# A change to a kernel

A Trainium2 kernel in raw Bass. Each change is traced through the code before it is run; then its result is given, and at the end why.

## The inputs

From the reference program:

~~~python
D_MODEL = 1024
BATCH = 1
SEQ = 256
DEPTH = 2
HEAD_DIM = 64
N_HEADS = D_MODEL // HEAD_DIM
N_HEADS_DIL = (3 * N_HEADS) // 4
N_HEADS_FOX = N_HEADS - N_HEADS_DIL
D_DIL = N_HEADS_DIL * HEAD_DIM
D_FOX = N_HEADS_FOX * HEAD_DIM
D_MIX = D_DIL + D_FOX
D_PROJ = 3 * D_DIL + 3 * D_FOX + N_HEADS_FOX
DILATED_PATTERNS = ((128, 1), (512, 4), (2048, 16))
BLOCK = 128
ROPE_THETA = 10000.0
N_EXPERTS = 16
N_GROUPS = 4
EXPERTS_PER_GROUP = N_EXPERTS // N_GROUPS
TOP_K = 2
D_FF_EXPERT = D_MODEL
DEEPNORM_ALPHA = (2.0 * DEPTH) ** 0.25
DEEPNORM_BETA = (8.0 * DEPTH) ** -0.25
LN_EPS = 1e-5
RMS_EPS = 1e-6
kernel_name = 'hymba_longnet_fox_grouped_moe_deepnorm'
_drawn_inputs = setup_inputs
def setup_inputs(seed: int = 0) -> dict:
    key = jax.random.key(seed)
    ks = jax.random.split(key, 16)
    f32 = jnp.float32
    def nrm(k, shape, scale):
        return jax.random.normal(k, shape, f32) * scale
    x = jax.random.normal(ks[0], (BATCH, SEQ, D_MODEL), f32)
    col_scale = jnp.concatenate([
        jnp.ones((2 * D_DIL,), f32), jnp.full((D_DIL,), DEEPNORM_BETA, f32),
        jnp.ones((2 * D_FOX,), f32), jnp.full((D_FOX,), DEEPNORM_BETA, f32),
        jnp.ones((N_HEADS_FOX,), f32)])
    w_in = nrm(ks[1], (DEPTH, D_MODEL, D_PROJ), D_MODEL ** -0.5) * col_scale
    b_forget = 3.0 + nrm(ks[2], (DEPTH, N_HEADS_FOX), 0.5)
    g_dil = 1.0 + nrm(ks[3], (DEPTH, D_DIL), 0.02)
    g_fox = 1.0 + nrm(ks[4], (DEPTH, D_FOX), 0.02)
    w_out = nrm(ks[5], (DEPTH, D_MIX, D_MODEL), D_MIX ** -0.5 * DEEPNORM_BETA)
    ln1_g = 1.0 + nrm(ks[6], (DEPTH, D_MODEL), 0.02)
    ln1_b = nrm(ks[7], (DEPTH, D_MODEL), 0.02)
    w_router = nrm(ks[8], (D_MODEL, N_EXPERTS), D_MODEL ** -0.5)
    b_router = nrm(ks[9], (N_EXPERTS,), 0.01)
    w_gate = nrm(ks[10], (DEPTH, N_EXPERTS, D_MODEL, D_FF_EXPERT), D_MODEL ** -0.5)
    w_up = nrm(ks[11], (DEPTH, N_EXPERTS, D_MODEL, D_FF_EXPERT), D_MODEL ** -0.5)
    w_down = nrm(ks[12], (DEPTH, N_EXPERTS, D_FF_EXPERT, D_MODEL), D_FF_EXPERT ** -0.5 * DEEPNORM_BETA)
    ln2_g = 1.0 + nrm(ks[13], (DEPTH, D_MODEL), 0.02)
    ln2_b = nrm(ks[14], (DEPTH, D_MODEL), 0.02)
    return {'x': x, 'w_in': w_in, 'b_forget': b_forget, 'g_dil': g_dil, 'g_fox': g_fox,
            'w_out': w_out, 'ln1_g': ln1_g, 'ln1_b': ln1_b, 'w_router': w_router,
            'b_router': b_router, 'w_gate': w_gate, 'w_up': w_up, 'w_down': w_down,
            'ln2_g': ln2_g, 'ln2_b': ln2_b}
def setup_inputs(seed=0):
    import zlib
    import numpy as np
    out = dict(_drawn_inputs(seed))
    spreads = {}
    factors = {'g_fox': 3.08, 'g_dil': 3.034}
    for name, (base, spread) in spreads.items():
        noise = np.random.default_rng([zlib.crc32(name.encode()), seed]).standard_normal(out[name].shape)
        drawn = base * np.exp(spread * noise) if base else spread * noise
        out[name] = __import__('jax').numpy.asarray(drawn.astype(out[name].dtype))
    for name, factor in factors.items():
        out[name] = (out[name] * factor).astype(out[name].dtype)
    return out
~~~

## The kernel

This version passes the check below. Parts that the changes do not touch are left out, as marked.

~~~python
from contextlib import ExitStack
import numpy as np
import concourse.bass as bass
from concourse import mybir
ALU = mybir.AluOpType
ACT = mybir.ActivationFunctionType
AX = mybir.AxisListType
F32 = mybir.dt.float32
I32 = mybir.dt.int32
P = 128
DEPTH, SEQ, D = 2, 256, 1024
HD = 64
N_DIL, N_FOX = 12, 4
HEADS = N_DIL + N_FOX
PAIRS = HEADS // 2
D_DIL, D_FOX = N_DIL * HD, N_FOX * HD
Q_DIL, K_DIL, V_DIL = 0, D_DIL, 2 * D_DIL
Q_FOX = 3 * D_DIL
K_FOX, V_FOX = Q_FOX + D_FOX, Q_FOX + 2 * D_FOX
ZF = V_FOX + D_FOX
TB = SEQ // P
KB = D // P
CH = 512
PAIRS_DIL = N_DIL // 2
UNITS = 2 * TB
QK_SLOT = (2, 3, 4, 6, 8, 9, 10, 11)
V_SLOT = ((0, 1), (5, 7))
NEXP, NGRP, EPG = 16, 4, 4
W = 64
T = 32
MOST = NEXP + (2 * SEQ - 1) // (P + 1)
ITEMS = MOST + 1
SLOTS = 16
AT_ONCE = 2
EVEN, UP, DOWN, ODD = 0, 4, 8, 12
TURNS = NEXP + 1
GATE_TURNS = NEXP // 2 + 1
ALPHA = (2.0 * DEPTH) ** 0.25
LN_EPS, RMS_EPS = 1e-5, 1e-6
INV_SCALE = 8.0
NEG = -1e30
SKEYS = P + SEQ
C_ID, C_AID = 0, P
C_TRI0 = 2 * P
C_MDIL = C_TRI0 + SEQ
C_MFOX = C_MDIL + SKEYS
C_COS = C_MFOX + SKEYS
C_SIN = C_COS + SEQ
C_ROT = C_SIN + SEQ
C_IOTA = C_ROT + P
C_PLACES = C_IOTA + SEQ
C_UP = C_PLACES + 4 * P
C_LO = C_UP + 8 * 16
C_L16 = C_LO + 8 * 16
C_ODD = C_L16 + NEXP * NEXP
C_END = C_ODD + NEXP
def constants():
# ... lines 58 to 68 left out
        at = b * P
# ... lines 70 to 84 left out
    t[:, C_UP:C_UP + 128] = np.tile((i4[None] > i4[:, None]).astype(np.float32).ravel(), 8)
    t[:, C_LO:C_LO + 128] = np.tile((i4[None] < i4[:, None]).astype(np.float32).ravel(), 8)
# ... lines 87 to 90 left out
def pair_cols(p):
    if p < PAIRS_DIL:
        return Q_DIL + p * P, K_DIL + p * P
    return Q_FOX + (p - PAIRS_DIL) * P, K_FOX + (p - PAIRS_DIL) * P
def slots_of(w, blocks):
    *lead, rows, cols = w.shape
    w = w.reshape(*lead, rows // (blocks * P), blocks, P, cols)
    return np.ascontiguousarray(np.moveaxis(w, -2, -3)).reshape(*lead, rows // (blocks * P), P, blocks * cols)
# ... lines 99 to 122 left out
def build(nc, x, w_in, w_out, w_gate, w_up, w_down, small, router, ln, consts, out):
    with ExitStack() as ctx:
        def sb(name, shape, dt=F32):
            return ctx.enter_context(nc.sbuf_tensor(name, shape, dt))
        def sem(name):
            return ctx.enter_context(nc.semaphore(name))
# ... lines 129 to 163 left out
        wr_sum = sb("wr_sum", [P, 2, NEXP])
        wr_tot = sb("wr_tot", [P, 2, NEXP])
        sel = sb("sel", [P, TB, NEXP])
        rank_tab = sb("rank_tab", [P, TB, NEXP])
        gate_tab = sb("gate_tab", [P, TB, NEXP])
        nsub = sb("nsub", [P, 2, NEXP])
        wide_shift = sb("wide_shift", [P, 1])
        wide = sb("wide", [P, NEXP + 1])
        kind_step = sb("kind_step", [P, 2, NEXP])
        itab = sb("itab", [P, 4, ITEMS])
        startf = sb("startf", [P, DEPTH + 1])
        start_i = sb("start_i", [P, DEPTH + 1], I32)
        n_i = sb("n_i", [P, DEPTH], I32)
        expert_i = sb("expert_i", [P, DEPTH * ITEMS], I32)
        kind_i = sb("kind_i", [P, DEPTH * ITEMS], I32)
        odd_i = sb("odd_i", [P, NEXP], I32)
        last_i = sb("last_i", [P, DEPTH * ITEMS], I32)
        v_tok = work[:, 0:2048].rearrange("p (t c) -> p t c", t=TB)
        raw = work[:, 0:2048].rearrange("p (t c) -> p t c", t=TB)
        oT = work[:, 2048:4096].rearrange("p (k s) -> p k s", k=KB)
        qk_raw = work[:, 4096:5120].rearrange("p (b s) -> p b s", b=2)
        turned_sin = work[:, 5120:5632]
        sq = work[:, 5632:6144].rearrange("p (b s) -> p b s", b=2)
        cum_by_head = work[0:N_FOX, 2048:3072].rearrange("p (f s) -> p f s", f=N_FOX)
        zflat = work[:]
        xg = zflat[:, 0:1024].rearrange("p (k s) -> p k s", k=KB)
        silu = zflat[:, 1024:2048]
        act = zflat[:, 2048:3072]
        act_t = zflat[:, 3072:4096]
# ... lines 193 to 196 left out
        lo = ctx.enter_context(nc.psum_tensor("lo", [P, 4, 512], F32))
        acc = ctx.enter_context(nc.psum_tensor("acc", [P, 4, 512], F32))
# ... lines 199 to 202 left out
        tri0 = cst[:, C_TRI0:C_TRI0 + SEQ]
        ones = cst[:, C_TRI0 + P:C_TRI0 + 2 * P]
# ... lines 205 to 212 left out
        h_ready = sem("h_ready")
# ... lines 214 to 253 left out
        sel_ready = sem("sel_ready")
        ranks_done = sem("ranks_done")
        counts_done = sem("counts_done")
        plan_ready = sem("plan_ready")
        dve_step = sem("dve_step")
        place_ready, gathered, xg_ready = sem("place_ready"), sem("gathered"), sem("xg_ready")
# ... lines 260 to 263 left out
        passed = sem("passed")
# ... lines 265 to 269 left out
        CONST_LOADS = 2
        SMALL = 16
        block = ctx.enter_context(nc.Block())
        @block.sync
        def _(sp):
            for s in range(SLOTS):
                sp.sem_inc(ring_free[s], 1)
            sp.sem_inc(proj_done, 1)
            def load_small(layer):
                sp.dma_start(params[:], small[bass.ds(layer, 1)].rearrange("l p n -> p (l n)")).then_inc(small_full, 16)
            sp.dma_start(cst[:, C_ID:C_ID + P], consts[:, C_ID:C_ID + P]).then_inc(ident_full, 16)
            sp.dma_start(h[:], x_v).then_inc(x_full, 16)
            def load_matrix(layer, m, expert, first, turn):
                for i in range(4 // AT_ONCE):
                    s = first + i * AT_ONCE
                    for free in ring_free[s:s + AT_ONCE]:
                        sp.wait_ge(free, turn)
                    src = expert_v[m][:, bass.ds(layer, 1), bass.ds(expert, 1), i, :]
                    sp.dma_start(ring[:, s:s + AT_ONCE, :].rearrange("p s n -> p (s n)"),
                                 src.rearrange("p l e f -> p (l e f)")).then_inc(ring_full[s], 16)
            with sp.Fori(0, DEPTH) as l:
                turn = sp.snap(l * TURNS + 1)
                gate_turn = sp.snap(l * GATE_TURNS + 1)
                for s in range(ODD):
                    if s == 2:
                        sp.wait_ge(proj_done, 2 * l + 1)
                        load_small(l)
                    if s == 4:
                        sp.sem_inc(passed, 1)
                        with sp.If(l < 1):
                            sp.dma_start(cst[:, P:C_END], consts[:, P:C_END]).then_inc(const_full, 16)
                            sp.dma_start(rparams[:], router).then_inc(const_full, 16)
                        sp.sem_inc(passed, 1)
                    sp.wait_ge(ring_free[s], gate_turn if s < UP else turn)
                    src = w_in_v[:, bass.ds(l, 1), s, :]
                    sp.dma_start(ring[:, s, :], src.rearrange("p l n -> p (l n)")).then_inc(ring_full[s], 16)
                for q in range(4):
                    sp.wait_ge(ring_free[ODD + q], gate_turn)
                    src = w_out_v[:, bass.ds(l, 1), q, :]
                    sp.dma_start(ring[:, ODD + q, :], src.rearrange("p l n -> p (l n)")).then_inc(ring_full[ODD + q], 16)
                load_matrix(l, 0, 0, EVEN, sp.snap(gate_turn + 1))
                load_matrix(l, 1, 0, UP, sp.snap(turn + 1))
                load_matrix(l, 2, 0, DOWN, sp.snap(turn + 1))
                load_matrix(l, 0, 1, ODD, sp.snap(gate_turn + 1))
                with sp.Fori(0, NEXP // 2 - 1) as j:
                    for i, first in ((1, EVEN), (2, ODD)):
                        load_matrix(l, 0, sp.snap(2 * j + i + 1), first, sp.snap(gate_turn + j + 2))
                        load_matrix(l, 1, sp.snap(2 * j + i), UP, sp.snap(turn + 2 * j + i + 1))
                        load_matrix(l, 2, sp.snap(2 * j + i), DOWN, sp.snap(turn + 2 * j + i + 1))
                load_matrix(l, 1, NEXP - 1, UP, sp.snap(turn + NEXP))
                load_matrix(l, 2, NEXP - 1, DOWN, sp.snap(turn + NEXP))
            sp.wait_ge(h_ready, 2 + 4 * DEPTH)
            sp.dma_start(out_v, h[:]).then_inc(out_full, 16)
            sp.wait_ge(out_full, 16)
        @block.gpsimd
        def _(pool):
            def load_norm(layer, which):
                for i in range(2):
                    v = ln[bass.ds(layer, 1), 2 * which + i]
                    pool.dma_start(ln_gb[:, i, :], v.rearrange("l d -> (l d)").partition_broadcast(P)).then_inc(ln_full, 16)
            with pool.Fori(0, DEPTH) as l:
                pool.wait_ge(h_ready, 4 * l + 2)
                pool.sem_inc(passed, 1)
                load_norm(l, 0)
                pool.wait_ge(h_ready, 4 * l + 4)
                pool.sem_inc(passed, 1)
                load_norm(l, 1)
        @block.tensor
        def _(pe):
            def turn_block(src, t, release=None):
                for b in range(2):
# ... lines 341 to 346 left out
                    mm.then_inc(turned, 1)
            def seed(t):
                for half in range(2):
                    nc.tensor.matmul(acc[:, 2 * t + half, :], alpha_ident, h[:, t, half * 512:(half + 1) * 512],
                                     start=True, stop=False, skip_group_check=True)
            def full_of(s, fulls):
                return fulls[2] if s % AT_ONCE else fulls[UP <= s < ODD]
# ... lines 354 to 385 left out
            def rotate(l, p, release):
# ... lines 387 to 393 left out
                nc.tensor.matmul(acc[:, 2, SEQ:2 * SEQ], rotate_by, qk_raw[:, p % 2, SEQ:2 * SEQ], start=False,
                                 stop=True, skip_group_check=True).then_inc(rot_done, 1)
            def scores(l, p):
                if p < PAIRS_DIL:
# ... lines 398 to 434 left out
            def sum_squares(g):
# ... lines 436 to 439 left out
                mm.then_inc(ssq_done, 1)
            def mix(l, t, ks, banks, first, last, fulls):
                for k in ks:
                    if t == 0 and k % 2 == 0:
                        pe.wait_ge(ring_full[ODD + k // 2], full_of(ODD + k // 2, fulls))
                    pe.wait_ge(o_copied, PAIRS * l + k + 1)
                    for half in range(2):
# ... lines 447 to 449 left out
                    if t == 1 and k in (1, 3):
                        mm.then_inc(ring_free[ODD + k // 2], 1)
                return mm
            def gather(ks, release=None):
                for k in ks:
                    for t in range(TB):
                        mm = nc.tensor.matmul(lo[:, 2 + k // 4, (k % 4) * P:(k % 4 + 1) * P],
                                              h[:, t, k * P:(k + 1) * P], place_t[:, t],
                                              start=(k % 4 == 0 and t == 0), stop=(t == 1), skip_group_check=True)
                        if release is not None and k == ks[0] and t == 0:
                            mm.then_inc(release, 1)
                    if k % 4 == 3:
                        mm.then_inc(gathered, 1)
# ... lines 463 to 468 left out
            def turn_gates():
                for t in range(TB):
                    mm = nc.tensor.transpose(lo[:, 3, t * P:(t + 1) * P], place_tg[:, t], ident)
                mm.then_inc(placeT_done, 1)
            def quarter(at, bank, lhsT, s, col, start, stop):
                return nc.tensor.matmul(lo[at * T:(at + 1) * T, bank, :], lhsT, ring[:, s, col:col + 512],
                                        start=start, stop=stop, skip_group_check=True)
            def tiny_gate_up(first, gate_full, full):
                for i in range(4):
                    if i % AT_ONCE == 0:
                        pe.wait_ge(ring_full[first + i], gate_full)
                        pe.wait_ge(ring_full[UP + i], full)
                    for kk in range(2):
                        k = 2 * i + kk
                        x_k, col, ends = xg[:, k, 0:T], kk * D, (k == 0, k == KB - 1)
                        quarter(2, 0, x_k, first + i, col, *ends)
                        gate = quarter(3, 0, x_k, first + i, col + 512, *ends)
                        up0 = quarter(0, 0, x_k, UP + i, col, *ends)
                        up1 = quarter(1, 0, x_k, UP + i, col + 512, *ends)
                    if i < 3:
                        gate.then_inc(ring_free[first + i], 1)
                        up1.then_inc(ring_free[UP + i], 1)
                    else:
                        gate.then_inc(gate_done, 1)
                        up0.then_inc(ring_free[first + 3], 1)
                        up1.then_inc(up_done, 1)
            def tiny_item(full, g, turn):
                pe.wait_ge(place_ready, turn + 1)
                gather(range(3), ring_free[UP + 3])
                pe.wait_ge(act_ready, g + 1)
                turn_gates()
                for b in range(4):
                    mm = nc.tensor.transpose(lo[:, 1, b * W:(b + 1) * W], act[0:W, b * P:(b + 1) * P], ident[0:W, 0:W])
                mm.then_inc(act_turned, 1)
                gather(range(3, 4))
                pe.wait_ge(act_t_ready, g + 1)
                for s in range(4):
                    if s % AT_ONCE == 0:
                        pe.wait_ge(ring_full[DOWN + s], full)
                    for half in range(2):
                        for kk in range(2):
                            f = 2 * s + kk
                            at = (f % 4) * W + (f // 4) * T
                            mm = quarter(2 * half + kk, 0, act_t[:, at:at + T], DOWN + s, kk * D + half * 512,
                                         s == 0, s == 3)
                    mm.then_inc(down_done if s == 3 else ring_free[DOWN + s], 1)
                pe.wait_ge(placeT_ready, g + 1)
                gather(range(4, KB), ring_free[DOWN + 3])
                scatter_halves(g)
            def scatter_halves(g):
# ... lines 519 to 524 left out
                mm.then_inc(scattered, 1)
            def narrow_gate(first, gate_full, full):
                for i in range(4):
                    if i % AT_ONCE == 0:
                        pe.wait_ge(ring_full[first + i], gate_full)
                    for kk in range(2):
                        k = 2 * i + kk
                        mm = halves(0, xg[:, k, 0:W], first + i, kk, k == 0, k == KB - 1)
                    mm.then_inc(gate_done if i == 3 else ring_free[first + i], 1)
                pe.wait_ge(ring_full[UP], full)
                halves(1, xg[:, 0, 0:W], UP, 0, True, False).then_inc(ring_free[first + 3], 1)
            def narrow_item(full, g, turn):
                for i in range(4):
                    if i >= 1 and i % AT_ONCE == 0:
                        pe.wait_ge(ring_full[UP + i], full)
                    for k in range(max(2 * i, 1), 2 * i + 2):
                        mm = halves(1, xg[:, k, 0:W], UP + i, k % 2, False, k == KB - 1)
                    mm.then_inc(up_done if i == 3 else ring_free[UP + i], 1)
                pe.wait_ge(place_ready, turn + 1)
                gather(range(3), ring_free[UP + 3])
                pe.wait_ge(act_ready, g + 1)
                for b in range(4):
                    mm = nc.tensor.transpose(lo[:, 1, b * P:(b + 1) * P], act[:, b * P:(b + 1) * P], ident)
                mm.then_inc(act_turned, 1)
                turn_gates()
                gather(range(3, 4))
                pe.wait_ge(act_t_ready, g + 1)
                for s in range(4):
                    if s % AT_ONCE == 0:
                        pe.wait_ge(ring_full[DOWN + s], full)
                    for kk in range(2):
                        f = 2 * s + kk
                        at = (f % 4) * P + (f // 4) * W
                        mm = halves(0, act_t[:, at:at + W], DOWN + s, kk, f == 0, f == KB - 1)
                    mm.then_inc(down_done if s == 3 else ring_free[DOWN + s], 1)
                pe.wait_ge(placeT_ready, g + 1)
                gather(range(4, KB), ring_free[DOWN + 3])
                scatter_halves(g)
            def wide_product(bank, lhsT, s, kk, start, stop):
# ... lines 564 to 567 left out
                return mm
            def wide_gate(last, first, gate_full, full):
                for i in range(4):
                    if i % AT_ONCE == 0:
                        pe.wait_ge(ring_full[first + i], gate_full)
                    for kk in range(2):
                        k = 2 * i + kk
                        mm = wide_product(0, xg[:, k, :], first + i, kk, k == 0, k == KB - 1)
                    if i == 3:
                        mm.then_inc(gate_done, 1)
                    elif last:
                        mm.then_inc(ring_free[first + i], 1)
                pe.wait_ge(ring_full[UP], full)
                mm = wide_product(2, xg[:, 0, :], UP, 0, True, False)
                if last:
                    mm.then_inc(ring_free[first + 3], 1)
            def wide_item(last, full, g, turn):
                for i in range(4):
                    if i >= 1 and i % AT_ONCE == 0:
                        pe.wait_ge(ring_full[UP + i], full)
                    for k in range(max(2 * i, 1), 2 * i + 2):
                        mm = wide_product(2, xg[:, k, :], UP + i, k % 2, False, k == KB - 1)
                    if i == 3:
                        mm.then_inc(up_done, 1)
                    elif last:
                        mm.then_inc(ring_free[UP + i], 1)
                pe.wait_ge(act_ready, g + 1)
                for b in range(KB):
                    mm = nc.tensor.transpose(lo[:, b // 4, (b % 4) * P:(b % 4 + 1) * P], act[:, b * P:(b + 1) * P],
                                             ident)
                    if last and b == 0:
                        mm.then_inc(ring_free[UP + 3], 1)
                mm.then_inc(act_turned, 1)
                turn_gates()
                pe.wait_ge(place_ready, turn + 1)
                gather(range(4))
                pe.wait_ge(act_t_ready, g + 1)
                for s in range(4):
                    if s % AT_ONCE == 0:
                        pe.wait_ge(ring_full[DOWN + s], full)
                    for kk in range(2):
                        f = 2 * s + kk
                        mm = wide_product(0, act_t[:, f * P:(f + 1) * P], DOWN + s, kk, f == 0, f == KB - 1)
                    if s == 3:
                        mm.then_inc(down_done, 1)
                    elif last:
                        mm.then_inc(ring_free[DOWN + s], 1)
                pe.wait_ge(placeT_ready, g + 1)
                gather(range(4, KB), ring_free[DOWN + 3] if last else None)
                pe.wait_ge(y_ready, g + 1)
                for t in range(TB):
                    for half in range(2):
                        mm = nc.tensor.matmul(acc[:, 2 * t + half, :], place_gt[:, t * P:(t + 1) * P],
                                              y[:, half * 512:(half + 1) * 512],
                                              start=False, stop=True, skip_group_check=True)
                mm.then_inc(scattered, 1)
# ... lines 624 to 631 left out
            def logits(t, ks):
                for k in ks:
                    mm = nc.tensor.matmul(lo[:, 1 - t, 0:NEXP], actT[:, k, t * P:(t + 1) * P],
                                          wr_ln[:, k, :], start=(k == 0), stop=(k == KB - 1), skip_group_check=True)
                if ks[-1] == KB - 1:
                    mm.then_inc(logits_done, 1)
# ... lines 638 to 645 left out
            def sum_decay(l):
# ... lines 647 to 658 left out
                nc.tensor.matmul(acc[:, 0, P + SEQ:P + SEQ + 2 * NEXP], ones, wr_sum[:].rearrange("p a e -> p (a e)"),
                                 start=False, stop=True, skip_group_check=True).then_inc(cum_done, 1)
            def spread_decay(l):
                pe.wait_ge(cum_read, l + 1)
# ... lines 663 to 668 left out
            with pe.Fori(0, DEPTH) as l:
                pe.wait_ge(plan_ready, l + 1)
                start = pe.value_load(start_i[0:1, bass.ds(l, 1)], min_val=0, max_val=MOST * DEPTH)
                gate_full = pe.snap(l * (16 * GATE_TURNS) + 16)
                fulls = (gate_full, pe.snap(l * (16 * TURNS) + 16), pe.snap(l * 16 + 16))
                first_half, second_half = range(4), range(4, KB)
                pe.wait_ge(h_ready, 4 * l + 1)
                turn_block(h, 0)
                pe.wait_ge(actT_act, 8 * l + 2)
                values(l, 0, first_half, fulls)
                pe.wait_ge(h_ready, 4 * l + 2)
                turn_block(h, 1)
                values(l, 0, second_half, fulls)
# ... lines 682 to 727 left out
                mix(l, 0, (6, 7), y_banks[0], 6, 7, fulls).then_inc(proj_done, 1)
                mix(l, 1, (4, 5), x_banks[1], 0, 5, fulls).then_inc(dil_done, 1)
                pe.wait_ge(raw_ready, 2 * l + 1)
                turn_raw(0, (acc[:, 0, :], lo[:, 1, :]), ring_free[ODD + 2])
                mix(l, 1, (6, 7), y_banks[1], 6, 7, fulls).then_inc(proj_done, 1)
                pe.wait_ge(actT_act, 8 * l + 6)
                logits(0, first_half)
                pe.wait_ge(raw_ready, 2 * l + 2)
                turn_raw(1, y_banks[1], ring_free[ODD + 3])
                logits(0, second_half)
                pe.wait_ge(actT_act, 8 * l + 8)
                logits(1, range(KB))
                for t in range(TB):
                    pe.wait_ge(h_ready, 4 * l + 3 + t)
                    seed(t)
                pe.wait_ge(sel_ready, l + 1)
                both = sel[:].rearrange("p t e -> p (t e)")
                nc.tensor.matmul(lo[:, 0, 0:2 * NEXP], tri0[:, 0:P], both, start=True, stop=False, skip_group_check=True)
                nc.tensor.matmul(lo[:, 0, NEXP:2 * NEXP], ones, sel[:, 0, :], start=False, stop=True,
                                 skip_group_check=True).then_inc(ranks_done, 1)
                for t in range(TB):
                    mm = nc.tensor.matmul(lo[:, 1, 0:NEXP], ones, sel[:, t, :], start=(t == 0), stop=(t == 1),
                                          skip_group_check=True)
                mm.then_inc(counts_done, 1)
                turn0 = pe.snap(start + l + 1)
                pe.wait_ge(place_ready, turn0)
                gather(range(KB))
                pe.wait_ge(plan_ready, l + 2)
                n = pe.value_load(n_i[0:1, bass.ds(l, 1)], min_val=NEXP, max_val=MOST)
                with pe.Fori(0, n) as j:
                    g = pe.snap(start + j)
                    turn = pe.snap(turn0 + j)
                    expert = pe.value_load(expert_i[0:1, bass.ds(l * ITEMS + j, 1)], min_val=0, max_val=NEXP - 1)
                    kind = pe.value_load(kind_i[0:1, bass.ds(l * ITEMS + j, 1)], min_val=0, max_val=3)
                    odd = pe.snap(expert % 2)
                    full = pe.snap(l * (16 * TURNS) + expert * 16 + 32)
                    even_full = pe.snap(l * (16 * GATE_TURNS) + expert * 8 + 32)
                    odd_full = pe.snap(l * (16 * GATE_TURNS) + expert * 8 + 24)
                    pe.wait_ge(xg_ready, turn)
                    with pe.If(kind < 1):
                        with pe.If(odd < 1):
                            tiny_gate_up(EVEN, even_full, full)
                        with pe.Else():
                            tiny_gate_up(ODD, odd_full, full)
                        tiny_item(full, g, turn)
                    with pe.Else():
                        last = pe.value_load(last_i[0:1, bass.ds(l * ITEMS + j, 1)], min_val=0, max_val=1)
                        with pe.If(kind < 2):
                            with pe.If(odd < 1):
                                narrow_gate(EVEN, even_full, full)
                            with pe.Else():
                                narrow_gate(ODD, odd_full, full)
                            narrow_item(full, g, turn)
                        with pe.Else():
                            with pe.If(last > 0):
                                with pe.If(odd < 1):
                                    wide_gate(True, EVEN, even_full, full)
                                with pe.Else():
                                    wide_gate(True, ODD, odd_full, full)
                                wide_item(True, full, g, turn)
                            with pe.Else():
                                with pe.If(odd < 1):
                                    wide_gate(False, EVEN, even_full, full)
                                with pe.Else():
                                    wide_gate(False, ODD, odd_full, full)
                                wide_item(False, full, g, turn)
        @block.scalar
        def _(a):
            def root(out_ap, in_ap):
                return nc.scalar.activation(out_ap, in_ap, ACT.Sqrt)
            def ln_root_of(l, which, t):
                a.wait_ge(var_ready, 4 * l + 2 * which + t + 1)
                root(lnt[:, 1, t:t + 1], lnt[:, 0, t:t + 1]).then_inc(ln_root, 1)
            def copy_turned(l, use, t, banks):
                for b, bank in enumerate(banks):
                    a.wait_ge(turned, 8 * l + 4 * use + 2 * t + b + 1)
                    nc.scalar.copy(actT[:, 4 * b:4 * b + 4, t * P:(t + 1) * P], bank.rearrange("p (k s) -> p k s", k=4)
                                   ).then_inc(actT_act, 1)
            def copy_values(l, u):
                a.wait_ge(v_done, UNITS * l + u + 1)
                c, t = u // TB, u % TB
                nc.scalar.copy(v_tok[:, t, c * CH:(c + 1) * CH], acc[:, 3 if u else 1, :]).then_inc(v_copied, 1)
# ... lines 810 to 844 left out
            def rms_roots(l, g):
                a.wait_ge(ms_ready, 2 * l + g + 1)
                root(rms[:, 1, g, :], rms[:, 0, g, :]).then_inc(rms_root, 1)
            with a.Fori(0, DEPTH) as l:
                a.wait_ge(plan_ready, l + 1)
                start = a.value_load(start_i[0:1, bass.ds(l, 1)], min_val=0, max_val=MOST * DEPTH)
                for t in range(TB):
# ... lines 852 to 877 left out
                ln_root_of(l, 0, 0)
                copy_turned(l, 1, 0, (acc[:, 0, :], lo[:, 1, :]))
                copy_turned(l, 1, 1, (lo[:, 2, :], lo[:, 3, :]))
                ln_root_of(l, 0, 1)
                a.wait_ge(shifted, l + 1)
                nc.scalar.activation(rt[:, 1], rt[:, 0], ACT.Exp, scale=-1.0).then_inc(router_exp, 1)
                a.wait_ge(gathered, a.snap(2 * start + 2 * l + 2))
                for b in range(2):
                    op = nc.scalar.copy(xg[:, 4 * b:4 * b + 4, :], lo[:, 2 + b, :].rearrange("p (k s) -> p k s", k=4))
                op.then_inc(xg_ready, 1)
                a.wait_ge(plan_ready, l + 2)
                a.sem_inc(passed, 1)
                n = a.value_load(n_i[0:1, bass.ds(l, 1)], min_val=NEXP, max_val=MOST)
                with a.Fori(0, n) as j:
                    g = a.snap(start + j)
                    kind = a.value_load(kind_i[0:1, bass.ds(l * ITEMS + j, 1)], min_val=0, max_val=3)
                    with a.If(kind < 1):
                        a.wait_ge(gate_done, g + 1)
                        nc.scalar.activation(silu[0:W, 0:512], lo[W:P, 0, :], ACT.Silu).then_inc(silu_done, 1)
                        a.wait_ge(act_turned, g + 1)
                        nc.scalar.copy(act_t[:, 0:4 * W], lo[:, 1, 0:4 * W]).then_inc(act_t_ready, 1)
                    with a.Else():
                        with a.If(kind < 2):
                            a.wait_ge(gate_done, g + 1)
                            nc.scalar.activation(silu[:, 0:512], lo[:, 0, :], ACT.Silu).then_inc(silu_done, 1)
                            a.wait_ge(act_turned, g + 1)
                            nc.scalar.copy(act_t[:, 0:512], lo[:, 1, :]).then_inc(act_t_ready, 1)
                        with a.Else():
                            a.wait_ge(gate_done, g + 1)
                            for half in range(2):
# ... lines 908 to 916 left out
        def _(v):
            DVE_STEPS = 108
            steps = [0]
            base = [0]
            def step(ins):
                steps[0] += 1
                ins.then_inc(dve_step, 1)
                v.wait_ge(dve_step, base[0] + steps[0])
# ... lines 925 to 931 left out
            def norm_apply(l, which, t, src):
# ... lines 933 to 937 left out
                nc.vector.scalar_tensor_tensor(out=h[:, t, :], in0=h[:, t, :], scalar=lnt[:, 2, t:t + 1],
                                               in1=ln_gb[:, 1, :], op0=ALU.mult, op1=ALU.add).then_inc(h_ready, 1)
            def layer_norm(l, which, t, src):
                norm_stats(l, which, t, src)
                norm_apply(l, which, t, src)
# ... lines 943 to 1006 left out
            def ranks(dst, src, n):
# ... lines 1008 to 1016 left out
                step(nc.vector.tensor_reduce(dst, ca.rearrange("p (n j) -> p n j", j=4), AX.X, ALU.add))
            def place_tokens(expert, kind):
                for t in range(TB):
                    op = nc.vector.tensor_scalar(place_t[:, t], places[:, bass.ds(kind * P, P)],
                                                 rank_tab[:, t, bass.ds(expert, 1)], None, ALU.is_equal)
                op.then_inc(place_ready, 1)
            def place_gates(expert, kind):
                for t in range(TB):
                    nc.vector.tensor_scalar(place_tg[:, t], places[:, bass.ds(kind * P, P)],
                                            rank_tab[:, t, bass.ds(expert, 1)], gate_tab[:, t, bass.ds(expert, 1)],
                                            ALU.is_equal, ALU.mult)
            def copy_gathered(turn, half):
                v.wait_ge(gathered, turn * 2 + half + 1)
                op = nc.vector.tensor_copy(xg[:, 4 * half:4 * half + 4, :],
                                           lo[:, 2 + half, :].rearrange("p (k s) -> p k s", k=4))
                if half == 1:
                    op.then_inc(xg_ready, 1)
            def copy_gates(g):
                v.wait_ge(placeT_done, g + 1)
                nc.vector.tensor_copy(place_gt, lo[:, 3, 0:SEQ]).then_inc(placeT_ready, 1)
            nc.vector.memset(startf[:], 0.0)
            nc.vector.memset(wide[:], 0.0)
            nc.vector.memset(start_i[:], 0)
            nc.vector.memset(itab[:], 0.0).then_inc(plan_ready, 1)
            v.wait_ge(x_full, 16)
            nc.vector.memset(nsub[:, 0], 0.0).then_inc(h_ready, 1)
            nc.vector.memset(nsub[:, 1], 0.0).then_inc(h_ready, 1)
            with v.Fori(0, DEPTH) as l:
                base[0] = v.snap(l * DVE_STEPS)
                v.wait_ge(plan_ready, l + 1)
                start = v.value_load(start_i[0:1, bass.ds(l, 1)], min_val=0, max_val=MOST * DEPTH)
                v.wait_ge(forget_z, l + 1)
                step(nc.vector.tensor_tensor(fg[:, 0], acc[:, 0, 0:TB * N_FOX].rearrange("p (t n) -> p t n", t=TB),
                                             bf.to_broadcast([P, TB, N_FOX]), ALU.add))
                nc.vector.tensor_scalar(fg[:, 1], fg[:, 0], -1.0, 0.0, ALU.mult, ALU.max)
                nc.vector.scalar_tensor_tensor(out=fg[:, 2], in0=fg[:, 0], scalar=-1.0, in1=fg[:, 0],
# ... lines 1053 to 1130 left out
                nc.vector.scalar_tensor_tensor(out=sel[:].rearrange("p t (g i) -> p (t g) i", i=4),
                                               in0=in_grp.rearrange("p (g i) -> p g i", i=4), scalar=1.5, in1=chosen,
                                               op0=ALU.is_lt, op1=ALU.mult).then_inc(sel_ready, 1)
                v.wait_ge(ranks_done, l + 1)
                step(nc.vector.tensor_tensor(rank_tab[:],
                                             lo[:, 0, 0:TB * NEXP].rearrange("p (t e) -> p t e", t=TB), sel[:],
                                             ALU.mult))
                for t in range(TB):
                    nc.vector.tensor_scalar(place_t[:, t, 0:W], iota[:, 0:W], rank_tab[:, t, 0:1], None, ALU.is_equal)
                v.wait_ge(counts_done, l + 1)
                step(nc.vector.tensor_scalar(wide_shift[:], lo[:, 1, 0:1], W + 0.5, float(W), ALU.is_gt,
                                             ALU.mult))
                for t in range(TB):
                    op = nc.vector.tensor_scalar(place_t[:, t, W:P], iota[:, 0:W], wide_shift[:],
                                                 rank_tab[:, t, 0:1], ALU.add, ALU.is_equal)
                op.then_inc(place_ready, 1)
                turn0 = v.snap(start + l + 1)
                count = lo[:, 1, 0:NEXP]
# ... lines 1149 to 1155 left out
                step(nc.vector.tensor_tensor(upto, cst[:, C_L16:C_L16 + 256].rearrange("p (e f) -> p e f", e=NEXP),
                                             nsub[:, 0].unsqueeze(1).to_broadcast([P, NEXP, NEXP]), ALU.mult))
                step(nc.vector.tensor_reduce(nsub[:, 1], upto, AX.X, ALU.add))
                ended, ends = (pscratch[:, c:c + ITEMS * NEXP].rearrange("p (i e) -> p i e", i=ITEMS)
                               for c in (256, 768))
                cum = nsub[:, 1].unsqueeze(1).to_broadcast([P, ITEMS, NEXP])
                count_i = iota[:, 0:ITEMS].unsqueeze(2).to_broadcast([P, ITEMS, NEXP])
                nc.vector.tensor_tensor(ends, cum, count_i, ALU.is_equal)
                step(nc.vector.tensor_tensor(ended, cum, count_i, ALU.is_lt))
                nc.vector.tensor_reduce(itab[:, 2], ends, AX.X, ALU.add)
                step(nc.vector.tensor_reduce(itab[:, 0], ended, AX.X, ALU.add))
                step(nc.vector.tensor_tensor(ended, ended, kind_step[:, 1].unsqueeze(1).to_broadcast([P, ITEMS, NEXP]),
                                             ALU.mult))
                step(nc.vector.tensor_reduce(itab[:, 1], ended, AX.X, ALU.add))
                step(nc.vector.scalar_tensor_tensor(out=itab[:, 3], in0=itab[:, 1], scalar=wide[:, 0:1],
                                                    in1=iota[:, 0:ITEMS], op0=ALU.add, op1=ALU.add))
                own = l * ITEMS
                nc.vector.tensor_copy(odd_i[:], cst[:, C_ODD:C_END])
                nc.vector.tensor_scalar(expert_i[:, bass.ds(own, ITEMS)], itab[:, 0], NEXP - 1.0, None, ALU.min)
                nc.vector.tensor_scalar(kind_i[:, bass.ds(own, ITEMS)], itab[:, 3], -1.0, 0.0, ALU.add, ALU.max)
                nc.vector.tensor_copy(last_i[:, bass.ds(own, ITEMS)], itab[:, 2])
                nc.vector.tensor_copy(n_i[:, bass.ds(l, 1)], nsub[:, 1, NEXP - 1:NEXP])
                step(nc.vector.tensor_tensor(startf[:, bass.ds(l + 1, 1)], startf[:, bass.ds(l, 1)],
                                             nsub[:, 1, NEXP - 1:NEXP], ALU.add))
                nc.vector.tensor_copy(start_i[:, bass.ds(l + 1, 1)], startf[:, bass.ds(l + 1, 1)]
                                      ).then_inc(plan_ready, 1)
                step(nc.vector.tensor_tensor(rt[:, 5].rearrange("p t (g i) -> p (t g) i", i=4),
                                             best.rearrange("p (g i) -> p g i", i=4), chosen, ALU.mult))
                step(nc.vector.tensor_reduce(r2[:, 3], rt[:, 5], AX.X, ALU.add))
                step(nc.vector.reciprocal(r2[:, 4], r2[:, 3]))
                step(nc.vector.tensor_tensor(gate_tab[:], rt[:, 5],
                                             r2[:, 4].unsqueeze(2).to_broadcast([P, TB, NEXP]), ALU.mult))
                v.wait_ge(plan_ready, l + 2)
                v.wait_ge(gathered, turn0 * 2)
                v.sem_inc(passed, 1)
                n = v.value_load(n_i[0:1, bass.ds(l, 1)], min_val=NEXP, max_val=MOST)
                with v.Fori(0, n) as j:
                    g = v.snap(start + j)
                    turn = v.snap(turn0 + j)
                    at = v.snap(l * ITEMS + j)
                    kind = v.value_load(kind_i[0:1, bass.ds(at, 1)], min_val=0, max_val=3)
                    place_gates(v.value_load(expert_i[0:1, bass.ds(at, 1)], min_val=0, max_val=NEXP - 1), kind)
                    place_tokens(v.value_load(expert_i[0:1, bass.ds(at + 1, 1)], min_val=0, max_val=NEXP - 1),
                                 v.value_load(kind_i[0:1, bass.ds(at + 1, 1)], min_val=0, max_val=3))
                    v.wait_ge(up_done, g + 1)
                    v.wait_ge(silu_done, g + 1)
                    v.sem_inc(passed, 1)
                    with v.If(kind < 1):
                        nc.vector.tensor_tensor(act[0:W, 0:512], lo[0:W, 0, :], silu[0:W, 0:512], ALU.mult
                                                ).then_inc(act_ready, 1)
                        copy_gates(g)
                        copy_gathered(turn, 0)
                        v.wait_ge(down_done, g + 1)
                        nc.vector.tensor_copy(y[:, 0:512], lo[:, 0, :]).then_inc(y_ready, 1)
# ... lines 1210 to 1234 left out
_INS = ['x', 'w_in', 'b_forget', 'g_dil', 'g_fox', 'w_out', 'ln1_g', 'ln1_b', 'w_router', 'b_router',
        'w_gate', 'w_up', 'w_down', 'ln2_g', 'ln2_b']
def kernel(**inputs):
# ... lines 1238 to 1242 left out
    for name, a in lay_out(inputs).items():
        arrays[f"in_{name}_dram"] = a
        args.append(nc.dram_tensor(f"in_{name}_dram", a.shape, _mybir.dt.from_np(a.dtype), kind="ExternalInput").ap())
    args.append(nc.dram_tensor("out_dram", (1, SEQ, D), F32, kind="ExternalOutput").ap())
# ... lines 1247 to 1250 left out
~~~

## The check

Each version is built for the chip and then run in the instruction-level simulator with its race detector on. The run must end, and the outputs must be finite and agree with the reference within bounds. A version can fail by a data race, a semaphore race, a deadlock, NaN or inf, wrong values, a read of memory that it has not written, or a refusal by the build. The simulator fills memory that was never written with NaN and refuses most reads of bytes that still belong to an earlier tile. The race detector takes semaphore waits and drains, with what follows from them, as order. Queue order serves between TensorE's matmuls and transposes, except in the row-tile case below; on another engine it does not order a compute instruction's write after an earlier compute instruction's read, whatever the distance. It also counts as data races, when nothing orders them, two engines on one PSUM bank and 32-partition quadrant, reads included; two matmuls from different row tiles of one tiling mode into one bank and quadrant; and two Pool instructions in which different Q7 cores both read or both write the same 16 partitions, the cores being counted from each operand's start partition. A wait on an engine's compute instruction covers its earlier compute instructions. Most reads of SBUF or PSUM bytes last written under another tensor's name are refused, padding included.

## Change 1, to the kernel above

~~~diff
--- before.py
+++ after.py
@@ -30,6 +30,7 @@
 T = 32
 MOST = NEXP + (2 * SEQ - 1) // (P + 1)
 ITEMS = MOST + 1
+NO_KIND = 4
 SLOTS = 16
 AT_ONCE = 2
 EVEN, UP, DOWN, ODD = 0, 4, 8, 12
@@ -173,11 +174,11 @@
         itab = sb("itab", [P, 4, ITEMS])
         startf = sb("startf", [P, DEPTH + 1])
         start_i = sb("start_i", [P, DEPTH + 1], I32)
-        n_i = sb("n_i", [P, DEPTH], I32)
-        expert_i = sb("expert_i", [P, DEPTH * ITEMS], I32)
-        kind_i = sb("kind_i", [P, DEPTH * ITEMS], I32)
+        n_i = sb("n_i", [P, 2 * DEPTH], I32)
+        expert_i = sb("expert_i", [P, DEPTH * ITEMS + 1], I32)
+        kind_i = sb("kind_i", [P, DEPTH * ITEMS + 1], I32)
         odd_i = sb("odd_i", [P, NEXP], I32)
-        last_i = sb("last_i", [P, DEPTH * ITEMS], I32)
+        last_i = sb("last_i", [P, DEPTH * ITEMS + 1], I32)
         v_tok = work[:, 0:2048].rearrange("p (t c) -> p t c", t=TB)
         raw = work[:, 0:2048].rearrange("p (t c) -> p t c", t=TB)
         oT = work[:, 2048:4096].rearrange("p (k s) -> p k s", k=KB)
@@ -737,60 +738,67 @@
                 logits(0, second_half)
                 pe.wait_ge(actT_act, 8 * l + 8)
                 logits(1, range(KB))
-                for t in range(TB):
-                    pe.wait_ge(h_ready, 4 * l + 3 + t)
-                    seed(t)
-                pe.wait_ge(sel_ready, l + 1)
-                both = sel[:].rearrange("p t e -> p (t e)")
-                nc.tensor.matmul(lo[:, 0, 0:2 * NEXP], tri0[:, 0:P], both, start=True, stop=False, skip_group_check=True)
-                nc.tensor.matmul(lo[:, 0, NEXP:2 * NEXP], ones, sel[:, 0, :], start=False, stop=True,
-                                 skip_group_check=True).then_inc(ranks_done, 1)
-                for t in range(TB):
-                    mm = nc.tensor.matmul(lo[:, 1, 0:NEXP], ones, sel[:, t, :], start=(t == 0), stop=(t == 1),
-                                          skip_group_check=True)
-                mm.then_inc(counts_done, 1)
                 turn0 = pe.snap(start + l + 1)
-                pe.wait_ge(place_ready, turn0)
-                gather(range(KB))
-                pe.wait_ge(plan_ready, l + 2)
-                n = pe.value_load(n_i[0:1, bass.ds(l, 1)], min_val=NEXP, max_val=MOST)
-                with pe.Fori(0, n) as j:
-                    g = pe.snap(start + j)
-                    turn = pe.snap(turn0 + j)
-                    expert = pe.value_load(expert_i[0:1, bass.ds(l * ITEMS + j, 1)], min_val=0, max_val=NEXP - 1)
-                    kind = pe.value_load(kind_i[0:1, bass.ds(l * ITEMS + j, 1)], min_val=0, max_val=3)
-                    odd = pe.snap(expert % 2)
-                    full = pe.snap(l * (16 * TURNS) + expert * 16 + 32)
-                    even_full = pe.snap(l * (16 * GATE_TURNS) + expert * 8 + 32)
-                    odd_full = pe.snap(l * (16 * GATE_TURNS) + expert * 8 + 24)
-                    pe.wait_ge(xg_ready, turn)
-                    with pe.If(kind < 1):
-                        with pe.If(odd < 1):
-                            tiny_gate_up(EVEN, even_full, full)
+                with pe.Fori(0, 2) as real:
+                    with pe.If(real > 0):
+                        pe.wait_ge(sel_ready, l + 1)
+                        both = sel[:].rearrange("p t e -> p (t e)")
+                        nc.tensor.matmul(lo[:, 0, 0:2 * NEXP], tri0[:, 0:P], both, start=True, stop=False, skip_group_check=True)
+                        nc.tensor.matmul(lo[:, 0, NEXP:2 * NEXP], ones, sel[:, 0, :], start=False, stop=True,
+                                         skip_group_check=True).then_inc(ranks_done, 1)
+                        for t in range(TB):
+                            mm = nc.tensor.matmul(lo[:, 1, 0:NEXP], ones, sel[:, t, :], start=(t == 0), stop=(t == 1),
+                                                  skip_group_check=True)
+                        mm.then_inc(counts_done, 1)
+                        pe.wait_ge(place_ready, turn0)
+                        gather(range(KB))
+                        for t in range(TB):
+                            pe.wait_ge(h_ready, 4 * l + 3 + t)
+                            seed(t)
+                        pe.wait_ge(plan_ready, l + 2)
+                        pe.sem_inc(passed, 1)
+                    n = pe.value_load(n_i[0:1, bass.ds(2 * l + real, 1)], min_val=1, max_val=MOST)
+                    with pe.Fori(0, n) as j:
+                        g = pe.snap(start + j)
+                        turn = pe.snap(turn0 + j)
+                        at = pe.snap(real * (l * ITEMS + j + 1))
+                        expert = pe.value_load(expert_i[0:1, bass.ds(at, 1)], min_val=0, max_val=NEXP - 1)
+                        kind = pe.value_load(kind_i[0:1, bass.ds(at, 1)], min_val=0, max_val=NO_KIND)
+                        odd = pe.value_load(odd_i[0:1, bass.ds(expert, 1)], min_val=0, max_val=1)
+                        full = pe.snap(l * (16 * TURNS) + expert * 16 + 32)
+                        even_full = pe.snap(l * (16 * GATE_TURNS) + expert * 8 + 32)
+                        odd_full = pe.snap(l * (16 * GATE_TURNS) + expert * 8 + 24)
+                        with pe.If(kind < 1):
+                            pe.wait_ge(xg_ready, turn)
+                            with pe.If(odd < 1):
+                                tiny_gate_up(EVEN, even_full, full)
+                            with pe.Else():
+                                tiny_gate_up(ODD, odd_full, full)
+                            tiny_item(full, g, turn)
                         with pe.Else():
-                            tiny_gate_up(ODD, odd_full, full)
-                        tiny_item(full, g, turn)
-                    with pe.Else():
-                        last = pe.value_load(last_i[0:1, bass.ds(l * ITEMS + j, 1)], min_val=0, max_val=1)
-                        with pe.If(kind < 2):
-                            with pe.If(odd < 1):
-                                narrow_gate(EVEN, even_full, full)
+                            last = pe.value_load(last_i[0:1, bass.ds(at, 1)], min_val=0, max_val=1)
+                            with pe.If(kind < 2):
+                                pe.wait_ge(xg_ready, turn)
+                                with pe.If(odd < 1):
+                                    narrow_gate(EVEN, even_full, full)
+                                with pe.Else():
+                                    narrow_gate(ODD, odd_full, full)
+                                narrow_item(full, g, turn)
                             with pe.Else():
-                                narrow_gate(ODD, odd_full, full)
-                            narrow_item(full, g, turn)
-                        with pe.Else():
-                            with pe.If(last > 0):
-                                with pe.If(odd < 1):
-                                    wide_gate(True, EVEN, even_full, full)
-                                with pe.Else():
-                                    wide_gate(True, ODD, odd_full, full)
-                                wide_item(True, full, g, turn)
-                            with pe.Else():
-                                with pe.If(odd < 1):
-                                    wide_gate(False, EVEN, even_full, full)
-                                with pe.Else():
-                                    wide_gate(False, ODD, odd_full, full)
-                                wide_item(False, full, g, turn)
+                                with pe.If(kind < NO_KIND):
+                                    pe.wait_ge(xg_ready, turn)
+                                    with pe.If(last > 0):
+                                        with pe.If(odd < 1):
+                                            wide_gate(True, EVEN, even_full, full)
+                                        with pe.Else():
+                                            wide_gate(True, ODD, odd_full, full)
+                                        wide_item(True, full, g, turn)
+                                    with pe.Else():
+                                        with pe.If(odd < 1):
+                                            wide_gate(False, EVEN, even_full, full)
+                                        with pe.Else():
+                                            wide_gate(False, ODD, odd_full, full)
+                                        wide_item(False, full, g, turn)
         @block.scalar
         def _(a):
             def root(out_ap, in_ap):
@@ -887,10 +895,10 @@
                 op.then_inc(xg_ready, 1)
                 a.wait_ge(plan_ready, l + 2)
                 a.sem_inc(passed, 1)
-                n = a.value_load(n_i[0:1, bass.ds(l, 1)], min_val=NEXP, max_val=MOST)
+                n = a.value_load(n_i[0:1, bass.ds(2 * l + 1, 1)], min_val=NEXP, max_val=MOST)
                 with a.Fori(0, n) as j:
                     g = a.snap(start + j)
-                    kind = a.value_load(kind_i[0:1, bass.ds(l * ITEMS + j, 1)], min_val=0, max_val=3)
+                    kind = a.value_load(kind_i[0:1, bass.ds(l * ITEMS + j + 1, 1)], min_val=0, max_val=3)
                     with a.If(kind < 1):
                         a.wait_ge(gate_done, g + 1)
                         nc.scalar.activation(silu[0:W, 0:512], lo[W:P, 0, :], ACT.Silu).then_inc(silu_done, 1)
@@ -1037,6 +1045,9 @@
             nc.vector.memset(startf[:], 0.0)
             nc.vector.memset(wide[:], 0.0)
             nc.vector.memset(start_i[:], 0)
+            nc.vector.memset(n_i[:], 1)
+            nc.vector.memset(expert_i[:], 0)
+            nc.vector.memset(kind_i[:], NO_KIND)
             nc.vector.memset(itab[:], 0.0).then_inc(plan_ready, 1)
             v.wait_ge(x_full, 16)
             nc.vector.memset(nsub[:, 0], 0.0).then_inc(h_ready, 1)
@@ -1169,12 +1180,12 @@
                 step(nc.vector.tensor_reduce(itab[:, 1], ended, AX.X, ALU.add))
                 step(nc.vector.scalar_tensor_tensor(out=itab[:, 3], in0=itab[:, 1], scalar=wide[:, 0:1],
                                                     in1=iota[:, 0:ITEMS], op0=ALU.add, op1=ALU.add))
-                own = l * ITEMS
+                own = l * ITEMS + 1
                 nc.vector.tensor_copy(odd_i[:], cst[:, C_ODD:C_END])
                 nc.vector.tensor_scalar(expert_i[:, bass.ds(own, ITEMS)], itab[:, 0], NEXP - 1.0, None, ALU.min)
                 nc.vector.tensor_scalar(kind_i[:, bass.ds(own, ITEMS)], itab[:, 3], -1.0, 0.0, ALU.add, ALU.max)
                 nc.vector.tensor_copy(last_i[:, bass.ds(own, ITEMS)], itab[:, 2])
-                nc.vector.tensor_copy(n_i[:, bass.ds(l, 1)], nsub[:, 1, NEXP - 1:NEXP])
+                nc.vector.tensor_copy(n_i[:, bass.ds(2 * l + 1, 1)], nsub[:, 1, NEXP - 1:NEXP])
                 step(nc.vector.tensor_tensor(startf[:, bass.ds(l + 1, 1)], startf[:, bass.ds(l, 1)],
                                              nsub[:, 1, NEXP - 1:NEXP], ALU.add))
                 nc.vector.tensor_copy(start_i[:, bass.ds(l + 1, 1)], startf[:, bass.ds(l + 1, 1)]
@@ -1188,11 +1199,11 @@
                 v.wait_ge(plan_ready, l + 2)
                 v.wait_ge(gathered, turn0 * 2)
                 v.sem_inc(passed, 1)
-                n = v.value_load(n_i[0:1, bass.ds(l, 1)], min_val=NEXP, max_val=MOST)
+                n = v.value_load(n_i[0:1, bass.ds(2 * l + 1, 1)], min_val=NEXP, max_val=MOST)
                 with v.Fori(0, n) as j:
                     g = v.snap(start + j)
                     turn = v.snap(turn0 + j)
-                    at = v.snap(l * ITEMS + j)
+                    at = v.snap(l * ITEMS + j + 1)
                     kind = v.value_load(kind_i[0:1, bass.ds(at, 1)], min_val=0, max_val=3)
                     place_gates(v.value_load(expert_i[0:1, bass.ds(at, 1)], min_val=0, max_val=NEXP - 1), kind)
                     place_tokens(v.value_load(expert_i[0:1, bass.ds(at + 1, 1)], min_val=0, max_val=NEXP - 1),
~~~

### Trace

1. The diff, hunk by hunk.
- Hunk 1: adds the constant `NO_KIND = 4`.
- Hunk 2: `n_i` grows to `[P, 4]`; `expert_i`, `kind_i`, `last_i` grow to `[P, 41]` (MOST = 16 + 511 // 129 = 19, ITEMS = 20). `odd_i` stays `[P, 16]`.
- Hunk 3: TensorE's item loop is wrapped in `Fori(0, 2) as real`. Rank and count matmuls (`lo` banks 0, 1), `gather` (`lo` banks 2, 3), `seed` (`acc`) and the `plan_ready` wait go under `If(real > 0)`, with `seed` now after `gather`. A `sem_inc(passed, 1)` is added. `n` is read at `2 * l + real`, the tables at `at = real * (l * ITEMS + j + 1)`. `odd` is now loaded from `odd_i`. The `xg_ready` wait moves into the branches.
- Hunk 4: ScalarE reads `n_i[2 * l + 1]` and `kind_i[l * ITEMS + j + 1]`.
- Hunk 5: three VectorE memsets at start: `n_i` to 1, `expert_i` to 0, `kind_i` to 4.
- Hunks 6 and 7: VectorE writes and reads the tables one column later, and `n_i` at `2 * l + 1`.

2. The first trip, l = 0, real = 0, by hand. The `If(real > 0)` block is skipped, and with it `pe.wait_ge(plan_ready, l + 2)`. The only wait on the plan that TensorE has passed is `pe.wait_ge(plan_ready, l + 1)`, value 1, at the top of the layer. That increment sits on `nc.vector.memset(itab[:], 0.0).then_inc(plan_ready, 1)`, which follows the three new memsets, so the wait covers them. Then `n = n_i[0] = 1`, j = 0, `at = 0 * 1 = 0`, `expert = expert_i[0] = 0`, `kind = kind_i[0] = 4`. These three reads have a writer and an order.

3. Who writes `odd_i` before its new read? The line is `odd = pe.value_load(odd_i[0:1, bass.ds(expert, 1)], min_val=0, max_val=1)`, unconditional in the item loop, so it runs at real = 0 with expert 0. The old TensorE code used `pe.snap(expert % 2)` and did not read this tensor. The printed start block of VectorE sets `startf`, `wide`, `start_i`, `n_i`, `expert_i`, `kind_i`, `itab` and `nsub`, but not `odd_i`. The only printed writer is `nc.vector.tensor_copy(odd_i[:], cst[:, C_ODD:C_END])`, inside the layer loop.

4. Can that copy come before the read at l = 0, real = 0? In VectorE's stream the copy stands after `v.wait_ge(ranks_done, l + 1)` and `v.wait_ge(counts_done, l + 1)`. Those two semaphores are raised by TensorE matmuls that now lie inside `If(real > 0)`, that is on the second trip. TensorE's sequencer loads `odd_i[0]` on the first trip, before it issues those matmuls. So the chain is: read of `odd_i[0]`, then the `ranks_done` matmul, then VectorE's wait, then the first write of `odd_i`. The read precedes the write on every schedule. The bytes were never written. That the value goes unused when kind is 4 does not remove the read.

5. The same question for `last_i`. With kind = 4, `If(kind < 1)` fails and the `Else` starts with `last = pe.value_load(last_i[0:1, bass.ds(at, 1)], min_val=0, max_val=1)` at column 0, before the test `kind < NO_KIND`. No memset of `last_i` is printed. Its only printed writer, `tensor_copy(last_i[:, bass.ds(own, ITEMS)], itab[:, 2])`, covers columns 1 to 20 for l = 0 and 21 to 40 for l = 1. Column 0 is never written, in either layer. This is a second read of unwritten memory, a few instructions after the first.

6. Lines 1053 to 1130 and 1149 to 1155 of the VectorE block are left out; the printed start block runs unbroken from `memset(startf)` to the layer loop, and the diff adds no write of `odd_i` or `last_i` column 0.

7. The rest of the dummy trip. With kind = 4 all three tests (`< 1`, `< 2`, `< NO_KIND`) fail, so no matmul is issued and no semaphore is waited on or raised. Had `pe.wait_ge(xg_ready, turn)` stayed outside the branches, it would wait for value 1 ahead of the `gather` that leads to it; its move into the branches closes that hang.

8. A write after the dummy reads. At l = 1, real = 0, TensorE reads `odd_i[0]`, written in layer 0 and ordered by `plan_ready` 2. VectorE rewrites `odd_i` in layer 1 after `ranks_done` 2, raised by a matmul that follows the load. `n_i[2]`, `expert_i[0]`, `kind_i[0]` keep their memset values, since later writes go to `n_i` columns 1 and 3 and table columns from 1 up. There is an open point, for `n_i` as for `expert_i` and `kind_i`: `tensor_copy(n_i[:, 1])`, for one, rewrites memset bytes on the same engine, but VectorE itself passes `v.wait_ge(plan_ready, l + 1)` between them, and that orders the pair.

9. Indices on the real trip. For l = 0: TensorE `at` = j + 1, from 1 to n ≤ 19. For l = 1: 21 to 39. VectorE's look-ahead `at + 1` reaches at most 20 + 18 + 1 + 1 = 40, the last of 41 columns, and 20 for l = 0; both are in the written ranges. ScalarE uses the same shifted columns. The values written at `own` are clamped as before. All three engines agree on `n_i[2 * l + 1]`.

10. Semaphore counts. `ranks_done`, `counts_done` and `gathered` are still raised once per layer from this block, as real > 0 holds on one trip. `g` and `turn` on the real trip equal the old values. `passed` gains an increment; no printed line waits on it.

11. Moving `seed` after `gather`: does a wait go missing? `gather` reads `h[:, t]`, which `norm_apply` writes with `then_inc(h_ready, 1)`. Formerly the waits `h_ready ≥ 4 * l + 3 + t` stood before `gather`; now they follow it. `gather` is held by `pe.wait_ge(place_ready, turn0)`, raised by a VectorE instruction, and a wait on that instruction covers earlier VectorE instructions. Whether both `norm_apply` calls precede it is in the left-out lines 1053 to 1130. The printed VectorE lines from `sel_ready` to `place_ready` to the item loop hold no such call apart from seven hidden lines. Any fault here lies on the trip real = 1, later than step 4. A hang from the new order needs `sel_ready` or `place_ready` to depend on `seed`, which raises no semaphore.

12. Weighing. The read of `odd_i[0]` at l = 0, real = 0 comes before its first write on every schedule, through the chain `ranks_done` and `counts_done`; the read of `last_i[0]` follows and is never written at all. Both are certain on the printed lines and are met before the reordered `gather`, whose risk is only possible. The build has no new operand type to refuse, as `value_load` of an int32 SBUF column at a register offset has the form used for `kind_i`. The run should stop at the first dummy trip with a read of memory that was never written.

Verdict before the run: it reads memory that it has not written, or goes out of bounds (chance of passing: 9 in 100).

### Result

The version read memory that it had not written, or went out of bounds.

~~~text
RuntimeError: Attempt to read data for sbuf tensor odd_i (id: 48) accessed memory that's uninitialized
~~~

## Why change 1 failed

Another version passed the same check. Against the failing version:

~~~diff
--- before.py
+++ after.py
@@ -1047,6 +1047,8 @@
             nc.vector.memset(start_i[:], 0)
             nc.vector.memset(n_i[:], 1)
             nc.vector.memset(expert_i[:], 0)
+            nc.vector.memset(odd_i[:], 0)
+            nc.vector.memset(last_i[:], 0)
             nc.vector.memset(kind_i[:], NO_KIND)
             nc.vector.memset(itab[:], 0.0).then_inc(plan_ready, 1)
             v.wait_ge(x_full, 16)
~~~

The message names `odd_i`. Change 1 adds a dummy trip, `real` = 0, to TensorE's item loop and loads `odd = pe.value_load(odd_i[0:1, bass.ds(expert, 1)], min_val=0, max_val=1)` outside every branch. At l = 0 TensorE's only wait on the plan by then is `plan_ready` 1, raised by `memset(itab[:], 0.0)`, and no memset before it covers `odd_i`. The one printed writer, `tensor_copy(odd_i[:], cst[:, C_ODD:C_END])`, follows `v.wait_ge(ranks_done, l + 1)`, which TensorE raises only under `If(real > 0)`. So `odd_i[0]` is read before it is written, and the check refuses a read of unwritten memory; the rule comes from the check and the message. In the earlier kernel TensorE used `pe.snap(expert % 2)` and made no such read.

The repair adds `memset(odd_i[:], 0)` ahead of the `plan_ready` increment, which TensorE waits on, so the read gets a defined, ordered value. It also adds `memset(last_i[:], 0)`, which covers column 0, the trace's second fault; a failure there alone was not run.

By the code, with kind = 4 neither `odd` nor `last` steers a branch or an address, so likely only the checker objects.

The trace in hindsight. The forecast was right. Step 4 decided it, with step 3 finding the single printed writer of `odd_i`; the message names that tensor. Step 10 miscounts one semaphore: `gather(range(KB))` raises `gathered` twice in this block, at k = 3 and k = 7, not once per layer; the count is the same as before the change, so the forecast does not depend on it. The `last_i` fault of step 5 was not reached, but the passing version adds its memset too. Steps 3, 5 and 6 assumed no writer in left-out lines; the message confirms that for `odd_i`. Step 11 rested on left-out VectorE lines: the passing version keeps `gather` ahead of the `h_ready` waits, so the race detector accepts that order in the simulator, which settles nothing about the chip. The build remark in step 12 rested on the form used for `kind_i`; the build accepted it.

To carry over. When a loop gains a dummy trip that skips the wait on the plan, list every `value_load` that trip still executes, unused values included, and find for each column a writer ordered before the wait the trip does pass.
